# A change to a kernel

A Trainium2 kernel in raw Bass. Each change is traced through the code before it is run; then its result is given, and at the end why.

## The inputs

From the reference program:

~~~python
D_MODEL = 1024
BATCH = 1
SEQ = 1024
DEPTH = 1
HEAD_DIM = 64
N_HEADS = 4
BRANCH_W = N_HEADS * HEAD_DIM
N_BRANCH = 4
Q_BLOCK = 128
CMP_BLOCK = 32
SEL_BLOCK = 64
SEL_TOPK = 16
NSA_WINDOW = 512
SWA_WINDOW = 128
SWA_KV_HEADS = 2
RET_CHUNK = 128
RMS_EPS = 1e-6
LN_EPS = 1e-5
NEG_INF = -1e30
TINY = 1e-30
FORCED_SCORE = 1e4
IN_WIDTHS = (
    BRANCH_W, 6 * HEAD_DIM, 3 * N_HEADS, BRANCH_W,
    BRANCH_W, SWA_KV_HEADS * HEAD_DIM, SWA_KV_HEADS * HEAD_DIM, BRANCH_W,
    BRANCH_W, BRANCH_W, BRANCH_W, BRANCH_W,
    BRANCH_W, BRANCH_W, BRANCH_W, BRANCH_W,
)
IN_W = sum(IN_WIDTHS)
IN_OFFSETS = tuple(int(v) for v in np.cumsum(IN_WIDTHS)[:-1])
D_MIX = D_MODEL
D_CONF = D_MIX // 4
D_ATT = D_MIX // 4
D_SC = D_MIX // 4
D_POOL = D_MIX - D_CONF - D_ATT - D_SC
N_ATT_HEADS = D_ATT // HEAD_DIM
CONF_KERNEL = 31
SC_KERNEL = 3
POOL_WINDOWS = (2, 4, 8, 16)
N_POOL_GROUPS = len(POOL_WINDOWS)
POOL_GROUP_DIM = D_POOL // N_POOL_GROUPS
D_FF = 4 * D_MODEL
def setup_inputs(seed=0):
    out = dict(first_inputs(seed))
    for name, value in second_inputs(seed + 1).items():
        if name != "x":
            out[name + "_2"] = value
    return out
def setup_inputs(seed=0):
    import zlib
    import numpy as np
    out = dict(_drawn_inputs(seed))
    spreads = {}
    factors = {'b_ada': 3.53,
     'norm_g': 3.641,
     'cmp_pos': 8.0,
     'sink': 200.0,
     'b_forget_2': 8.0,
     'conf_ln_g_2': 3.643,
     'conf_ln_b_2': 21.35,
     'pool_scale_2': 2.775,
     'g_ple_pre_2': 5.764}
    for name, (base, spread) in spreads.items():
        noise = np.random.default_rng([zlib.crc32(name.encode()), seed]).standard_normal(out[name].shape)
        drawn = base * np.exp(spread * noise) if base else spread * noise
        out[name] = jnp.asarray(drawn.astype(out[name].dtype))
    for name, factor in factors.items():
        out[name] = (out[name] * factor).astype(out[name].dtype)
    return out
~~~

## The kernel

This version passes the check below. Parts that the changes do not touch are left out, as marked.

~~~python
import itertools
from contextlib import ExitStack
import numpy as np
import concourse.bass as bass
from concourse import mybir
ALU = mybir.AluOpType
ACT = mybir.ActivationFunctionType
F32 = mybir.dt.float32
F32R = mybir.dt.float32r
BF16 = mybir.dt.bfloat16
I32 = mybir.dt.int32
AX = mybir.AxisListType.X
P = 128
S = 1024
D = 1024
NC = D // P
NB = S // P
H = 4
DH = 64
BW = H * DH
HALF = 512
FF = 4 * D
NCMP = S // 32
# ... lines 24 to 26 left out
QSCALE = DH ** -0.5
# ... lines 28 to 35 left out
UPS = FF // P // NEIGHTH
# ... lines 37 to 68 left out
def dense_part_events(names):
    return [("dense", INDEX[n], part) for n in names for part in range(PARTS[BLOCKS[INDEX[n]][0]])]
def last_part(ev):
    return ev[2] == PARTS[BLOCKS[ev[1]][0]] - 1
# ... lines 73 to 84 stand in the diff
    total = sum(weight(ev) for ev in steps)
    out, done, passed = [], 0, 0.0
    for n, ev in enumerate(dense):
        out.append(ev)
        while done < len(steps) and passed + weight(steps[done]) / 2 <= (n + 1) * total / len(dense):
            passed += weight(steps[done])
            out.append(steps[done])
            done += 1
    return out + steps[done:]
# ... lines 94 to 102 left out
def pieces(p):
    return -(-pair(p)[4] // 4)
# ... lines 105 to 118 stand in the diff
    last = first + n - 1
    def split(p, q):
        return ([("ksplit", p)] if p <= last and p in KSPLITS else []) + ([("qsplit", q)] if q <= last else [])
# ... lines 122 to 132 left out
    for p in range(first, last + 1):
        score, bias = scored(p + 2, 0)
        out += split(p + 2, p + 3) + [("turn_p", p, 0, 0)] + score + [("turn_p", p, 1, 0), ("frow", p)]
        out += ([("exp", p + 1)] if p < last else []) + bias
        factor = [("factor", p + 1)] if p < last else []
        if pieces(p) > 1:
            score, bias = scored(p + 2, 1)
# ... lines 140 to 158 left out
def opened(events, a, b):
    first, second = dense_part_events([a]), dense_part_events([b])
    at = events.index(first[0])
    rest = [ev for ev in events if ev not in first and ev not in second]
    pair = []
    for i, ev in enumerate(first):
# ... lines 165 to 175 left out
    at = events.index(g0[0])
# ... lines 177 to 185 left out
def list_timeline():
    def merge_names(br):
# ... lines 188 to 194 stand in the diff
    tl += proj[:middle] + [("gate_mod",)] + proj[middle:]
    ret = [("ret", n) for n in range(NB + 1)] + [("retnorm",)]
    proj = proj_events("B")
    tl += proj[:1] + [("gate_sum",)] + spread(proj[1:], ret)
    tl += z_events("D")
# ... lines 200 to 206 stand in the diff
                 [ev for s in range(5)
                  for ev in [("cmp", s)] + (soft_opening(U_SEL) if s == 2 else []) + [("pause",), ("pause",)]]
                 + soft_events(U_SEL, NSEL + NWIN))
    tl += z_events("A")
    tl += dense_part_events(merge_names("A"))
# ... lines 212 to 225 left out
    after = PARTS["F"]
# ... lines 227 to 241 left out
        tl = opened(tl, a, b)
# ... lines 243 to 246 left out
    for ev in TIMELINE:
# ... lines 248 to 258 left out
TILE = number_tiles()
# ... lines 260 to 265 left out
    at, out = 0, {}
# ... lines 267 to 272 left out
TABLES, NTABLE = table_layout()
EARLY = TABLES["strict"][0]
ADA_PARTS = [[(0, 2), (2, 4), (4, 6), (6, 7), (7, 8)], [(0, 2), (2, 4), (4, 6), (6, 8)]]
VECS = {}
# ... lines 277 to 286 left out
def build(nc, xT, pT, wstream, wada, vecs, tables, rtables, cw1, cw2, wpw, wpool, out):
    with ExitStack() as ctx:
        base = 16512
        K = 256
        def at(name, kib, shape, dt=F32):
            return nc.alloc_sbuf_tensor_at(name, shape, dt, offset=base + int(kib * 1024))
        def psum(name, shape):
            return ctx.enter_context(nc.psum_tensor(name, shape, F32))
        def sem(name):
            return ctx.enter_context(nc.semaphore(name))
# ... lines 297 to 312 left out
        cb = at("cb", 121, [P, S])
        wsum = at("wsum", 125, [P, S])
        cu = at("cu", 129, [P, 2, S])
        ytok = at("ytok", 137, [P, NB, BW])
        yfm = at("yfm", 137, [P, 2, S])
        zs2 = [at("zs2%d" % i, 137 + 4 * i, [P, S]) for i in range(2)]
        sbuf = [at("sbuf%d" % i, 145 + 4 * i, [P, S]) for i in range(2)]
        pbuf = [at("pbuf%d" % i, 153 + 4 * i, [P, S]) for i in range(2)]
        sq8 = at("sq8", 145, [P, NB, BW])
# ... lines 322 to 330 stand in the diff
        brk = at("brk", 169, [P, 2, S])
        brv = at("brv", 177, [P, 2, NB, P])
# ... lines 333 to 350 left out
        su = at("su", 88, [P, S])
        sx = at("sx", 92, [P, S])
# ... lines 353 to 369 left out
        nmx = small("nmx", [P, 4])
# ... lines 371 to 376 left out
        ci = small("ci", [P, NB, 4])
# ... lines 378 to 381 left out
        frow = at("frow", small_at[0], [P, P])
# ... lines 383 to 386 left out
        wpls = at("wpls", 165, [P, 2, P])
        def t_(name, a=0, n=None):
            o, w = TABLES[name]
            return tab[:, o + a:o + (w if n is None else a + n)]
        def v_(name, a=0, n=None):
            o, w = VECS[name]
# ... lines 393 to 403 stand in the diff
        x_summed, x_row = sem("x_summed"), sem("x_row")
        x_in = [sem("x_in%d" % half) for half in range(2)]
        ada_in = [[sem("ada_in%d%d" % (i, part)) for part in range((5, 4, 2)[i])] for i in range(3)]
# ... lines 407 to 435 stand in the diff
        pe_order = sem("pe_order")
        kh_done, kl_done, qh_done, ql_done, ada_acc, s_fac = (
            sem(n) for n in ("kh_done", "kl_done", "qh_done", "ql_done", "ada_acc", "s_fac"))
        k_mirrored = sem("k_mirrored")
        g_scaled, g_sig, e_done = (sem(n) for n in ("g_scaled", "g_sig", "e_done"))
        nrow, m_rstd, m_row, x_shifted = (sem(n) for n in ("nrow", "m_rstd", "m_row", "x_shifted"))
# ... lines 442 to 444 left out
        def wait_evacuated(eng, name, extra=0):
            g = TILE[name] + extra
            eng.wait_ge(slot_free[g % 2], g // 2 + 1)
        def wait_tile(eng, g):
            eng.wait_ge(tile_done, g + 1)
        def wait_split(eng, v, k):
            eng.wait_ge(x_lo if k % 2 else x_lo2, 4 * v + k // 2 + 1)
        def wait_all_split(eng, v):
            wait_split(eng, v, 6)
            wait_split(eng, v, 7)
# ... lines 455 to 460 stand in the diff
                    4: last_tile(INDEX["x7"]), 5: last_tile(INDEX["u%d_%d" % (NEIGHTH - 1, UPS - 1)])}
        def operand_version(name):
# ... lines 463 to 465 left out
        def flat(t):
            a = t[:]
            return a.rearrange("p a b -> p (a b)") if len(a.shape) == 3 else a
# ... lines 469 to 490 left out
        def _(sp):
# ... lines 492 to 506 left out
            sp.dma_start(tab[:, EARLY:NTABLE], tables[:, EARLY:NTABLE]).then_inc(tab_in, 16)
            sp.dma_start(rtab[:], rtables).then_inc(rtab_in, 16)
            for half in range(2):
                sp.dma_start(ada2[half][:], wada[2][:, :, half * HALF:(half + 1) * HALF]).then_inc(ada_in[2][half], 16)
            for ev in TIMELINE:
# ... lines 512 to 518 stand in the diff
                    for n in range(NC):
                        wait_split(sp, 1, n)
                        sp.dma_start(mm[:, n, :], xT[:, n, :]).then_inc(xres_in[n], 16)
                elif ev == ("dense", INDEX["Ecb1"], 4):
                    for n in range(NC):
                        sp.wait_ge(chunk_ready, n + 1)
                        sp.dma_start(res_dram[:, n, :], mm[:, n, :]).then_inc(res_out, 16)
# ... lines 526 to 545 left out
        def _(pe):
            mm_ = nc.tensor.matmul
# ... lines 548 to 746 left out
            def factor_rows(p):
                pe.wait_ge(s_fac, p + 1)
                pe.wait_ge(s_norm, p)
                for a in range(2):
                    at_ = 2 * (p % 2) + a
# ... lines 752 to 754 left out
            def values(p, c):
# ... lines 756 to 766 left out
            def forget_row(p, a):
                t = pair(p)[1]
                if (t, a) == (0, 0):
                    pe.wait_ge(f_ci, 1)
                    wait_evacuated(pe, "Ef")
                pe.wait_ge(s_biased, 2 * PIECE0[p])
                pe.wait_ge(f_cb, 2 * t + a)
                h = 2 * t + a
                for half in range(2):
# ... lines 776 to 824 stand in the diff
                    pe.wait_ge(c_pos, 1)
                    zts = [acmp[j * DH:(j + 1) * DH, :].rearrange("d (c l) -> d l c", l=32) for j in range(2)]
                    for l in range(32):
                        for j, zt in enumerate(zts):
                            o = mm_(psb[j][0:DH, 0:NCMP], cw1s[j * DH:(j + 1) * DH, l, :], zt[:, l, :],
# ... lines 830 to 836 left out
                elif s == 2:
# ... lines 838 to 840 left out
                    for first in (0, 2):
                        if first:
                            ordered(o)
                        for i in range(NB):
                            for h in (first, 3 - first):
                                r0 = DH * (h % 2)
# ... lines 847 to 891 left out
            for ev in TIMELINE:
# ... lines 893 to 910 left out
                elif ev[0] == "turn_p":
                    turn_p(*ev[1:])
                elif ev[0] == "frow":
                    factor_rows(ev[1])
                elif ev[0] == "values":
# ... lines 916 to 923 stand in the diff
                    forget_prep(ev[1])
                elif ev[0] == "norm2":
                    column_sum(1, ((pbuf[0], sq_added, 6), (sbuf[1], sq_done, 8)))
                    column_sum(2, ((acc2, tq_added, 6), (sqr2[1], tq_done, 8)), 1)
# ... lines 928 to 973 left out
                elif ev[0] == "poolpw":
                    t = ev[1]
                    pe.wait_ge(pl_done, t + 1)
                    pe.wait_ge(pw_in, 32)
# ... lines 978 to 984 stand in the diff
        def _(act):
# ... lines 986 to 1016 left out
            def evacuate(b):
# ... lines 1018 to 1026 left out
                elif name[0] in "DBCAE" and name[1] in "qk" and name[2:] in ("0", "1"):
# ... lines 1028 to 1031 left out
                    nc.scalar.activation(dst, slot[g % 2][:], ACT.Copy,
                                         scale=QSCALE if q else 1.0).then_inc(slot_free[g % 2], 1)
# ... lines 1034 to 1036 left out
                elif name[0] in "DBCAE" and name[1] in "vg":
                    br, t = name[0], int(name[2])
                    rows = NGATE if name[1] == "g" else P
                    wait_tile(act, g)
                    if br == "B":
                        wait_tile(act, TILE["turned Dv%d" % t])
                    elif br == "C" and t == 0:
                        wait_evacuated(act, "Dm7", 1)
                    elif br == "C":
                        act.wait_ge(s_scores, PIECE0[U_SEL])
                    elif br == "A" and t == 0:
# ... lines 1048 to 1053 stand in the diff
                        wait_all_split(act, 2)
                    nc.scalar.activation(zs[t][0:rows, :], slot[g % 2][0:rows, :],
                                         ACT.Sigmoid if name[1] == "g" else ACT.Copy).then_inc(slot_free[g % 2], 1)
# ... lines 1057 to 1078 left out
                elif name[0] == "o":
# ... lines 1080 to 1084 left out
                    nc.scalar.activation((acc2 if n == 0 else sqr2[n % 2])[:], mm[:, n, :], ACT.Square,
                                         scale=v_("final_g", n, 1)).then_inc(tq_done, 1)
# ... lines 1087 to 1140 left out
            def exponentials(p):
                ph, t, i, lo, nb = pair(p)
                act.wait_ge(s_negmax, p + 1)
                for a in range(2):
# ... lines 1145 to 1151 stand in the diff
            def turned_p(p, a, c):
                act.wait_ge(s_out, PIECE0[p] + c)
# ... lines 1154 to 1176 stand in the diff
                if n % 4 == 0:
                    act.wait_ge(x_in[n // 4], 16)
                if n >= 4:
                    act.wait_ge(x_summed, n - 3)
                nc.scalar.activation((sbuf + pbuf)[n % 4][:], mm[:, n, :], ACT.Square).then_inc(pq_done, 1)
            act.wait_ge(x_summed, NC)
            nc.scalar.activation(sbuf[0][0:1, :], ps4[0:1, :], ACT.Copy).then_inc(x_row, 1)
            std(0)
            split_weights(0)
            for ev in TIMELINE:
# ... lines 1187 to 1196 left out
                elif ev[0] in ("ytrans", "ymul"):
                    br, n = ev[1], ev[2]
                    r = BRANCHES.index(br)
# ... lines 1200 to 1206 stand in the diff
                elif ev[0] == "retnorm":
                    act.wait_ge(r_var, 1)
                    nc.scalar.activation(st32[:, 2, :], st32[:, 1, :], ACT.Sqrt, bias=t_("eps5"),
                                         scale=1.0 / DH).then_inc(r_sq, 1)
                elif ev[0] == "row":
                    p, a = ev[1:]
                    act.wait_ge(f_bc, 2 * pair(p)[1] + a + 1)
# ... lines 1214 to 1228 left out
                elif ev[0] == "ksplit":
# ... lines 1230 to 1234 left out
                    else:
                        act.wait_ge(k_mirrored, 32 if ph == "SWA" else 64)
                        act.wait_ge(y_lo, 2 if ph == "SWA" else 6)
                    if p:
# ... lines 1239 to 1246 stand in the diff
                        nc.scalar.activation(hsil[:, 0:NCMP], psb[0][0:DH, 0:NCMP], ACT.Silu).then_inc(c_hs, 1)
                        nc.scalar.activation(hsil[:, NCMP:].rearrange("p (a c) -> p a c", a=4),
                                             psb[1][0:DH, 0:NCMP].unsqueeze(1).to_broadcast([DH, 4, NCMP]), ACT.Silu
                                             ).then_inc(c_hs, 1)
                        act.wait_ge(c_kv, 1)
                        nc.scalar.activation(kct[:], ps6[:, 0:NCMP], ACT.Copy).then_inc(c_kvs, 1)
                        nc.scalar.activation(vc4[:], ps7[:, 0:DH], ACT.Copy).then_inc(c_kvs, 1)
                    elif ev[1] == 2:
                        act.wait_ge(c_sb, 1)
                        nc.scalar.activation(sbuf[0][:], sbuf[0][:], ACT.Exp).then_inc(c_e, 1)
# ... lines 1257 to 1263 stand in the diff
                    nc.scalar.activation(flat(ci), ps7[:, 0:4 * NB], ACT.Copy).then_inc(f_ci, 1)
                elif ev[0] == "norm1":
# ... lines 1266 to 1340 left out
        def _(pool):
# ... lines 1342 to 1364 left out
            def link(ins):
                chain[0] += 1
                ins.then_inc(pool_chain, 1)
                pool.wait_ge(pool_chain, chain[0])
# ... lines 1369 to 1383 left out
            for ev in TIMELINE:
# ... lines 1385 to 1422 left out
                elif ev[0] == "qsplit":
                    p = ev[1]
                    _, t, i = pair(p)[:3]
# ... lines 1426 to 1428 left out
                elif ev[0] == "ret" and 1 <= ev[1] < NB:
# ... lines 1430 to 1434 left out
                        pool.wait_ge(napplied, 1)
                    if n >= 2:
# ... lines 1437 to 1468 stand in the diff
                        split_wide(int(ev[0] != "norm1"), n, n, mm[:, n, :])
                elif ev[0] == "norm2":
# ... lines 1471 to 1491 left out
        def _(dve):
            v = nc.vector
            chain = [0]
            def link(ins):
                chain[0] += 1
                ins.then_inc(dve_chain, 1)
                dve.wait_ge(dve_chain, chain[0])
# ... lines 1499 to 1649 left out
            def bias(p, c):
# ... lines 1651 to 1654 left out
                if p >= 2:
                    dve.wait_ge(s_pt, turn_index(p - 2, 1, min(c, pieces(p - 2) - 1)) + 1)
                for a in range(2):
                    dst = ring[p % 2][:, a, b0 * P:b0 * P + w]
                    if ph == "FGT":
                        if c == 0:
                            dve.wait_ge(f_cb, 2 * t + 2)
                        ins = v.scalar_tensor_tensor(out=dst, in0=psb[a][:, 0:w],
# ... lines 1663 to 1668 stand in the diff
                    ins.then_inc(s_biased, 1)
                if c == pieces(p) - 1:
                    at_ = 2 * (p % 2)
                    nm = nmx[:, at_:at_ + 2]
                    dve.wait_ge(s_biased, 2 * PIECE0[p + 1])
# ... lines 1674 to 1678 left out
            def factor(p):
                ph, t, i, lo, nb = pair(p)
                at_ = 2 * (p % 2)
# ... lines 1682 to 1694 left out
            def outputs(p):
                ph, t, i, lo, nb = pair(p)
                y = yfm[:, t, i * P:(i + 1) * P]
                dve.wait_ge(s_out, PIECE0[p + 1])
                if p == U_SWA:
                    wait_tile(dve, TILE["yD1"])
                dve.wait_ge(s_rowsb, p + 1)
                if ph in ("SEL", "WIN"):
                    link(v.tensor_tensor(frow[:], ps7[:, 0:P], frow[:], ALU.mult))
# ... lines 1704 to 1734 stand in the diff
                    if n == 0:
                        dve.wait_ge(rtab_in, 16)
# ... lines 1737 to 1774 left out
            def compress(s):
# ... lines 1776 to 1780 left out
                elif s == 2:
# ... lines 1782 to 1798 left out
                    wait_evacuated(dve, "turned Ag1")
                    link(v.tensor_tensor(st32[:, 2, :].rearrange("p (h i) -> p h i", h=H),
                                         st32[:, 2, :].rearrange("p (h i) -> p h i", h=H),
# ... lines 1802 to 1808 stand in the diff
                            i = 4 * a + g
                            part = cmp_banks[g].rearrange("p (a t q) -> p a t q", a=2, t=2)[:, a, :, :]
                            ins = v.tensor_copy(yfm[:, :, i * P:(i + 1) * P], part)
# ... lines 1812 to 1839 left out
            v.tensor_tensor(gmul[:], gmul[:], v_("norm_g"), ALU.mult).then_inc(mod_done, 1)
            for ev in TIMELINE:
                if ev[0] == "dense":
                    if ev[2] == 7 and BLOCKS[ev[1]][1][0] == "g":
                        scale_gate(BLOCKS[ev[1]][1])
                    if last_part(ev):
# ... lines 1846 to 1852 stand in the diff
                    br, n = ev[1], ev[2]
                    g = TILE["y%s%d" % (br, n)]
                    wait_tile(dve, g)
                    wait_evacuated(dve, "%sz%d" % (br, n))
# ... lines 1857 to 1875 left out
                elif ev[0] == "bias":
                    bias(ev[1], ev[2])
                elif ev[0] == "factor":
# ... lines 1879 to 1886 stand in the diff
                    pooled(ev[1], ev[2])
                elif ev[0] == "conv":
                    t, k = ev[1], ev[2]
                    w = v_("dw", 31 * t + k, 1)
# ... lines 1891 to 1948 left out
                elif ev[0] in ("norm3", "norm4"):
                    k = 3 if ev[0] == "norm3" else 5
                    post, pre = ("g_mix_post", "g_mlp_pre") if k == 3 else ("g_mlp_post", "g_ple_pre")
                    row, first = rstd(k), 8 * (4 if k == 3 else 5)
# ... lines 1953 to 1970 left out
                elif ev[0] == "poolpw":
# ... lines 1972 to 1978 stand in the diff
                elif ev == ("conf", 0):
                    dve.wait_ge(m_mean, 1)
                    for t in range(2):
                        v.scalar_tensor_tensor(out=cacc[:, t, :], in0=ps4[:], scalar=-1.0 / BW, in1=cacc[:, t, :],
                                               op0=ALU.mult, op1=ALU.add).then_inc(m_cent, 1)
# ... lines 1984 to 1996 left out
def tables():
# ... lines 1998 to 2014 left out
    dist = (i // NCMP) * P + p - 32 * (i % NCMP) - 31
# ... lines 2016 to 2061 left out
        elif name[0] in "ox":
# ... lines 2063 to 2098 left out
    o, _ = VECS["bf"]
# ... lines 2100 to 2134 left out
~~~

## The check

Each version is built for the chip and then run in the instruction-level simulator with its race detector on. The run must end, and the outputs must be finite and agree with the reference within bounds. A version can fail by a data race, a semaphore race, a deadlock, NaN or inf, wrong values, a read of memory that it has not written, or a refusal by the build. The simulator fills memory that was never written with NaN and refuses most reads of bytes that still belong to an earlier tile.

## Change 1, to the kernel above

~~~diff
--- before.py
+++ after.py
@@ -73,12 +73,10 @@
 def weight(ev):
     if ev[0] == "gap":
         return ev[1]
-    if ev[0] in ("scores", "bias", "exp", "factor", "frow", "turn_p", "values", "qsplit", "ksplit"):
+    if ev[0] in ("scores", "bias", "exp", "factor", "frow", "turn_p", "values", "qsplit", "ksplit", "kpv", "kz", "kr"):
         return 0.0
     if ev[0] == "cmp":
         return 1.0
-    if ev[0] == "stick" and ev[1] < NSTICK:
-        return 1.0 + (HALF - stick_q0(ev[1])) / P
     return {"pause": 2.5, "row": 0.7, "fprep": 1.0, "poolpw": 1.0}.get(ev[0], 2.0)
 NTAPS_EARLY = 28
 def spread(dense, steps):
@@ -105,14 +103,22 @@
 PIECE0 = [int(v) for v in np.cumsum([0] + [pieces(p) for p in range(NPAIR)])]
 def piece(p, c):
     return 4 * c, min(4, pair(p)[4] - 4 * c)
-NRET, NSTICK, NSWA, NSEL, NWIN, NFGT = NB, H * 12, 16, 16, 16, 16
+NRET, NSTICK, NSWA, NSEL, NWIN, NFGT = NB, (H // 2) * 12, 16, 16, 16, 16
 U_SWA, U_SEL, U_WIN, U_FGT = 0, 16, 32, 48
-STICK = [(h, half, j) for h in range(H) for half in range(2) for j in range(4 * half + 3, -1, -1)]
+STICK = [(t, half, j) for t in range(H // 2) for half in range(2) for j in range(4 * half + 3, -1, -1)]
 STICK_DIAG = [j * P >= half * HALF for _, half, j in STICK]
 DIAG_COUNT = [int(v) for v in np.cumsum(STICK_DIAG)]
+CARRY_COUNT = [int(v) for v in np.cumsum([j < 4 * half + 3 for _, half, j in STICK])]
 def stick_q0(s):
     _, half, j = STICK[s]
     return max(0, j * P - half * HALF)
+def stick_events():
+    out = []
+    for s in range(NSTICK + 2):
+        gap = ("gap", 2.0 - 1.2 * (HALF - stick_q0(s)) / HALF if s < NSTICK else 1.0)
+        out += ([("kpv", s - 2), gap] if s >= 2 else []) + ([("kz", s), gap] if s < NSTICK else [])
+        out += [("kr", s), gap] if s <= NSTICK else []
+    return out
 def soft_opening(first):
     return [("ksplit", first), ("qsplit", first), ("qsplit", first + 1)]
 def soft_events(first, n):
@@ -188,7 +194,7 @@
         return [br + "m%d" % n for n in range(NC)]
     def z_events(br):
         ev = dense_part_events([br + "z0", br + "z1"])
-        return ev + [("ymul" if br in "BA" else "ytrans", br, n) for n in range(2)]
+        return ev + [("ymul" if br in "BCA" else "ytrans", br, n) for n in range(2)]
     tl = [("norm1",)]
     proj = proj_events("D")
     middle = proj.index(("dense", INDEX["Dq1"], 0))
@@ -200,7 +206,7 @@
     tl += spread(dense_part_events(merge_names("D")), soft_opening(U_SWA) + [("gap", 3.0)] + soft_events(U_SWA, NSWA))
     tl += proj_events("C")
     tl += z_events("B")
-    tl += spread(dense_part_events(merge_names("B")), [("stick", s) for s in range(NSTICK + 3)])
+    tl += spread(dense_part_events(merge_names("B")), stick_events())
     tl += proj_events("A")
     tl += z_events("C")
     tl += spread(dense_part_events(merge_names("C")),
@@ -322,9 +328,11 @@
         sring = [sbuf[0], sbuf[1], pbuf[0]]
         ptr = at("ptr", 157, [P, 2, HALF])
         ring = [at("ring0", 145, [P, 2, HALF]), at("ring1", 149, [P, 2, S])]
-        skt = [at("skt%d" % i, 145 + 2 * i, [P, HALF]) for i in range(4)]
-        ska = [at("ska%d" % i, 153 + 2 * i, [P, HALF]) for i in range(2)]
-        skl = [at("skl%d" % i, 157 + 2 * i, [P, HALF]) for i in range(2)]
+        skt = [at("skt%d" % i, 145 + 4 * i, [P, 2, HALF]) for i in range(2)]
+        skhi = at("skhi", 153, [P, 2, HALF], F32R)
+        sklo = at("sklo", 157, [P, 2, HALF], F32R)
+        skl = at("skl", 190, [P, 2, HALF])
+        tri_r = at("tri_r", 185, [P, P], F32R)
         cw1s = at("cw1s", 153, [P, 32, DH])
         tbuf = [at("tbuf0", 153, [P, S]), at("tbuf1", 157, [P, S])]
         brq = at("brq", 161, [P, 2, S])
@@ -393,11 +401,11 @@
             return vec[:, o + a:o + (w if n is None else a + n)]
         slot = [psum("slot%d" % i, [P, S]) for i in range(2)]
         ps4 = psum("ps4", [P, S])
-        ps6 = psum("ps6", [P, HALF])
-        ps7 = psum("ps7", [P, HALF])
+        ps67 = psum("ps67", [P, S])
+        ps6, ps7 = ps67[:, 0:HALF], ps67[:, HALF:S]
         psb = [ps4[:, 0:HALF], ps4[:, HALF:S]]
-        skz = [psb[0], psb[1], ps6]
-        cmp_banks = [psb[0], psb[1], ps6[:], ps7[:]]
+        skz = [bank[:].rearrange("p (a q) -> p a q", a=2) for bank in (ps4, ps67)]
+        cmp_banks = [psb[0], psb[1], ps6, ps7]
         res_dram = nc.dram_tensor("res_dram", [P, NC, S], F32, kind="Internal").ap()
         small_in, tab_in, raw_in, raw1_in, rtab_in = (
             sem(n) for n in ("small_in", "tab_in", "raw_in", "raw1_in", "rtab_in"))
@@ -407,29 +415,30 @@
         xres_in = [sem("xres_in%d" % n) for n in range(NC)]
         cmp_in, res_out, res_in, p_in, pw_in, out_done = (
             sem(n) for n in ("cmp_in", "res_out", "res_in", "p_in", "pw_in", "out_done"))
-        x_lo2, pq_done, pq_used, tq_done, tq_added, n2_t, res_odd, turned = (
-            sem(n) for n in ("x_lo2", "pq_done", "pq_used", "tq_done", "tq_added", "n2_t", "res_odd", "turned"))
+        x_lo2, pq_done, pq_used, tq_done, tq_added, n2_t, res_odd = (
+            sem(n) for n in ("x_lo2", "pq_done", "pq_used", "tq_done", "tq_added", "n2_t", "res_odd"))
         w_hi, w_lo, tile_done = sem("w_hi"), sem("w_lo"), sem("tile_done")
         slot_free = [sem("slot_free0"), sem("slot_free1")]
         x_hi, x_lo, x_src = sem("x_hi"), sem("x_lo"), sem("x_src")
         y_src, y_hi, y_lo = sem("y_src"), sem("y_hi"), sem("y_lo")
         u_src, u_hi, u_lo = sem("u_src"), sem("u_hi"), sem("u_lo")
-        prod_done, sum_done = sem("prod_done"), sem("sum_done")
+        sum_done = sem("sum_done")
         csil_done, mod_mm, mod_done, masks_done = sem("csil_done"), sem("mod_mm"), sem("mod_done"), sem("masks_done")
         chunk_ready, sq_done, sq_added, nsum, nstd, nrstd = (
             sem(n) for n in ("chunk_ready", "sq_done", "sq_added", "nsum", "nstd", "nrstd"))
         dve_chain, act_chain, pool_chain = sem("dve_chain"), sem("act_chain"), sem("pool_chain")
-        s_scores, s_biased, s_negmax, s_exp, s_pt, s_ptsb, s_out, s_norm, s_esk = (
-            sem(n) for n in ("s_scores", "s_biased", "s_negmax", "s_exp", "s_pt", "s_ptsb", "s_out", "s_norm", "s_esk"))
+        s_scores, s_biased, s_negmax, s_exp, s_pt, s_ptsb, s_out, s_norm = (
+            sem(n) for n in ("s_scores", "s_biased", "s_negmax", "s_exp", "s_pt", "s_ptsb", "s_out", "s_norm"))
         s_row, s_rowsb = sem("s_row"), sem("s_rowsb")
         r_s, r_st, r_qx, r_state, r_o, r_y, r_sq, r_var, ret_done = (
             sem(n) for n in ("r_s", "r_st", "r_qx", "r_state", "r_o", "r_y", "r_sq", "r_var", "ret_done"))
         k_z, k_abs, k_log, k_sp, k_sum, k_r, k_a, k_mask, k_o, k_y = (
             sem(n) for n in ("k_z", "k_abs", "k_log", "k_sp", "k_sum", "k_r", "k_a", "k_mask", "k_o", "k_y"))
+        k_hi, k_lo, k_neg, dist_in = sem("k_hi"), sem("k_lo"), sem("k_neg"), sem("dist_in")
         c_pos, c_h, c_hs, c_kv, c_kvs, c_s, c_sb, c_e, c_p, c_t, c_tb, c_o, c_y = (
             sem("c_%s" % n) for n in ("pos", "h", "hs", "kv", "kvs", "s", "sb", "e", "p", "t", "tb", "o", "y"))
-        f_x, f_abs, f_log, f_c, f_ct, f_ci, f_bc, f_cb = (
-            sem("f_%s" % n) for n in ("x", "abs", "log", "c", "ct", "ci", "bc", "cb"))
+        f_abs, f_log, f_c, f_ct, f_ci, f_bc, f_cb = (
+            sem("f_%s" % n) for n in ("abs", "log", "c", "ct", "ci", "bc", "cb"))
         conf_done, m_mean, m_cent, m_sq, m_var, m_std, m_hat, m_silu, m_pw, m_pool, m_pool_in, sc_done, pl_in, pl_done = (
             sem(n) for n in ("conf_done", "m_mean", "m_cent", "m_sq", "m_var", "m_std", "m_hat", "m_silu", "m_pw",
                              "m_pool", "m_pool_in", "sc_done", "pl_in", "pl_done"))
@@ -455,6 +464,7 @@
         def wait_residual(eng, k, n):
             eng.wait_ge(res_odd if n % 2 else res_added, 4 * k + n // 2 + 1)
         wide_row = t_("dist")
+        ska = t_("dist").rearrange("p (a q) -> p a q", a=2)
         ct = tab[:, TABLES["strict"][0]:TABLES["strict"][0] + S]
         windows = (wsum, zs[0])
         LAST_USE = {1: last_tile(INDEX["Am7"]), 2: last_tile(INDEX["o7"]), 3: last_tile(INDEX["Esb1"]),
@@ -512,7 +522,8 @@
                 if ev[0] == "dense" and ev[2] == 2 and 1 < ev[1] + 1 < nblocks:
                     load_weights(ev[1] + 1)
                 elif ev == ("cmp", 0):
-                    sp.wait_ge(k_y, H)
+                    sp.wait_ge(k_y, NSTICK)
+                    sp.dma_start(wide_row, tables[:, TABLES["dist"][0]:NTABLE]).then_inc(dist_in, 16)
                     sp.dma_start(cw1s[:], cw1).then_inc(cmp_in, 16)
                     sp.dma_start(cw2s[:], cw2).then_inc(cmp_in, 16)
                 elif ev == ("dense", INDEX["o0"], 3):
@@ -776,49 +787,47 @@
                     o = mm_(psb[half], t_("ident")[0:4, h:h + 1].to_broadcast([4, P]),
                             ct[0:4, half * HALF:(half + 1) * HALF], start=True, stop=True)
                 o.then_inc(f_bc, 1)
-            def stick(s):
-                if s < NSTICK:
-                    h, half, j = STICK[s]
-                    c0 = stick_q0(s)
-                    r0 = DH * (h % 2)
-                    if s == 0:
-                        wait_evacuated(pe, "Ck1")
-                        wait_evacuated(pe, "Ck0")
-                        wait_evacuated(pe, "turned Cv1")
-                        pe.wait_ge(s_norm, NSWA)
-                    if s >= 3:
-                        pe.wait_ge(k_a, s - 2)
-                    mm_(skz[s % 3][:, c0:HALF], brk[r0:r0 + DH, h // 2, j * P:(j + 1) * P],
-                        brq[r0:r0 + DH, h // 2, half * HALF + c0:(half + 1) * HALF],
-                        start=True, stop=True).then_inc(k_z, 1)
-                if 2 <= s < NSTICK + 2:
-                    m = s - 2
-                    h, half, j = STICK[m]
-                    c0 = stick_q0(m)
-                    first = j == 4 * half + 3
-                    pe.wait_ge(k_sp, m + 1)
-                    o = mm_(skz[m % 3][:, c0:HALF], t_("tri"), skt[m % 4][:, c0:HALF], start=False, stop=first,
-                            skip_group_check=True)
-                    if not first:
-                        pe.wait_ge(k_sum, m)
-                        o = mm_(skz[m % 3][:, c0:HALF], t_("negones"), skl[m % 2][:, c0:HALF], start=False,
-                                stop=True, skip_group_check=True)
-                    o.then_inc(k_r, 1)
-                if s >= 3:
-                    m = s - 3
-                    h, half, j = STICK[m]
-                    c0 = stick_q0(m)
-                    pe.wait_ge(k_a, m + 1)
-                    pe.wait_ge(k_mask, DIAG_COUNT[m])
-                    if half == 0 and j == 3 and h >= 1:
-                        pe.wait_ge(k_y, h)
-                    for i in range(c0 // P, 4):
-                        qb = 4 * half + i
-                        o = mm_(ps7[:, qb * DH:(qb + 1) * DH], ska[m % 2][:, i * P:(i + 1) * P],
-                                brv[:, h // 2, j, DH * (h % 2):DH * (h % 2) + DH],
-                                start=(half == 0 and j == 3 and i == 3), stop=(half == 1 and j == 0 and i == 3),
+            def stick_scores(m):
+                t, half, j = STICK[m]
+                c0 = stick_q0(m)
+                if m == 0:
+                    wait_evacuated(pe, "Ck1")
+                    wait_evacuated(pe, "Ck0")
+                    wait_evacuated(pe, "turned Cv1")
+                    pe.wait_ge(s_norm, NSWA)
+                if m >= 2:
+                    pe.wait_ge(k_y, m - 1)
+                for a in range(2):
+                    r = slice(a * DH, a * DH + DH)
+                    o = mm_(skz[m % 2][:, a, c0:HALF], brk[r, t, j * P:(j + 1) * P],
+                            brq[r, t, half * HALF + c0:(half + 1) * HALF], start=True, stop=True)
+                o.then_inc(k_z, 1)
+            def stick_sums(m):
+                _, half, j = STICK[m]
+                c0 = stick_q0(m)
+                pe.wait_ge(k_sp, m + 1)
+                if j < 4 * half + 3:
+                    pe.wait_ge(k_sum, m)
+                    for a in range(2):
+                        o = mm_(skz[m % 2][:, a, c0:HALF], t_("negones"), skl[:, a, c0:HALF], start=False, stop=False,
                                 skip_group_check=True)
-                    o.then_inc(k_o, 1)
+                    o.then_inc(k_neg, 1)
+                pe.wait_ge(k_hi, m + 2)
+                pe.wait_ge(k_lo, m + 1)
+                for x in (skhi, sklo):
+                    for a in range(2):
+                        o = mm_(skz[m % 2][:, a, c0:HALF], tri_r[:], x[:, a, c0:HALF], start=False, stop=x is sklo,
+                                skip_group_check=True)
+                o.then_inc(k_r, 1)
+            def stick_outputs(m):
+                t, half, j = STICK[m]
+                c0 = stick_q0(m)
+                pe.wait_ge(k_a, m + 1)
+                pe.wait_ge(k_mask, DIAG_COUNT[m])
+                for a in range(2):
+                    r = slice(a * DH, a * DH + DH)
+                    o = mm_(skz[m % 2][r, 0, c0:HALF], brv[:, t, j, r], ska[:, a, c0:HALF], start=True, stop=True)
+                o.then_inc(k_o, 1)
             def compress(s):
                 if s == 0:
                     pe.wait_ge(cmp_in, 32)
@@ -916,8 +925,12 @@
                     values(ev[1], ev[2])
                 elif ev[0] == "row":
                     forget_row(ev[1], ev[2])
-                elif ev[0] == "stick":
-                    stick(ev[1])
+                elif ev[0] == "kz":
+                    stick_scores(ev[1])
+                elif ev[0] == "kr" and ev[1] >= 1:
+                    stick_sums(ev[1] - 1)
+                elif ev[0] == "kpv":
+                    stick_outputs(ev[1])
                 elif ev[0] == "cmp":
                     compress(ev[1])
                 elif ev[0] == "fprep":
@@ -978,7 +991,7 @@
                     if t:
                         pe.wait_ge(m_pool_in, 2)
                     for half, bank in enumerate((ps6, ps7)):
-                        o = mm_(bank[:], wpls[:, t, :], (sx, su)[t][:, half * HALF:(half + 1) * HALF],
+                        o = mm_(bank, wpls[:, t, :], (sx, su)[t][:, half * HALF:(half + 1) * HALF],
                                 start=True, stop=True)
                     o.then_inc(m_pool, 1)
         @block.scalar
@@ -1048,6 +1061,7 @@
                         act.wait_ge(sum_done, 8)
                     elif br == "A":
                         act.wait_ge(y_lo, 4)
+                        act.wait_ge(k_sum, NSTICK)
                     elif br == "E" and t == 0:
                         wait_evacuated(act, "Eca1")
                     elif br == "E":
@@ -1145,7 +1159,7 @@
                     at_ = 2 * (p % 2) + a
                     if ph == "SWA":
                         nc.scalar.activation(esk[:, at_:at_ + 1], v_("sink", 2 * t + a, 1), ACT.Exp,
-                                             bias=nmx[:, at_:at_ + 1]).then_inc(s_esk, 1)
+                                             bias=nmx[:, at_:at_ + 1])
                     r = ring[p % 2][:, a, 0:nb * P]
                     nc.scalar.activation(r, r, ACT.Exp, bias=nmx[:, at_:at_ + 1],
                                          accum_out=den[:, at_:at_ + 1]).then_inc(s_exp, 1)
@@ -1154,23 +1168,26 @@
                 act.wait_ge(s_pt, turn_index(p, a, c) + 1)
                 w = piece(p, c)[1] * P
                 nc.scalar.activation(ptr[:, a, 0:w], ps6[:, 0:w], ACT.Copy).then_inc(s_ptsb, 1)
-            def stick(s):
-                if s == 0:
+            def stick_logs(m):
+                if m == 0:
                     act.preload_act_table_set("natural_log_exp_and_others")
-                if 2 <= s < NSTICK + 2:
-                    m = s - 2
-                    c0 = stick_q0(m)
-                    act.wait_ge(k_r, m + 1)
-                    if m >= 2:
-                        act.wait_ge(k_o, m - 1)
-                    nc.scalar.activation(ska[m % 2][:, c0:HALF], skz[m % 3][:, c0:HALF], ACT.Exp).then_inc(k_a, 1)
-                if s < NSTICK:
-                    c0 = stick_q0(s)
-                    t = skt[s % 4][:, c0:HALF]
-                    act.wait_ge(k_abs, s + 1)
-                    nc.scalar.activation(t, t, ACT.Exp, scale=-1.0).then_inc(act_chain, 1)
-                    act.wait_ge(act_chain, s + 1)
-                    nc.scalar.activation(t, t, ACT.Ln, bias=1.0).then_inc(k_log, 1)
+                t = skt[m % 2][:, :, stick_q0(m):HALF]
+                act.wait_ge(k_abs, m + 1)
+                nc.scalar.activation(t, t, ACT.Exp, scale=-1.0).then_inc(act_chain, 1)
+                act.wait_ge(act_chain, m + 1)
+                nc.scalar.activation(t, t, ACT.Ln, bias=1.0).then_inc(k_log, 1)
+            def stick_weights(m):
+                c0 = stick_q0(m)
+                act.wait_ge(k_r, m + 1)
+                if m >= 1:
+                    act.wait_ge(k_o, m)
+                nc.scalar.activation(ska[:, :, c0:HALF], skz[m % 2][:, :, c0:HALF], ACT.Exp).then_inc(k_a, 1)
+            def stick_high(m):
+                c0 = stick_q0(m)
+                if m == 0:
+                    nc.scalar.activation(tri_r[:], t_("tri"), ACT.Copy).then_inc(k_hi, 1)
+                act.wait_ge(k_sp, m + 1)
+                nc.scalar.activation(skhi[:, :, c0:HALF], skt[m % 2][:, :, c0:HALF], ACT.Copy).then_inc(k_hi, 1)
             act.wait_ge(small_in, 32)
             nc.scalar.activation(csil[:], v_("c"), ACT.Silu).then_inc(csil_done, 1)
             for n in range(NC):
@@ -1200,7 +1217,7 @@
                     if ev[0] == "ytrans":
                         wait_evacuated(act, "y%s%d" % (br, n))
                     else:
-                        act.wait_ge(y_src, 2 * "BA".index(br) + n + 1)
+                        act.wait_ge(y_src, 2 * "BCA".index(br) + n + 1)
                     if r:
                         wait_tile(act, last_tile(INDEX[BRANCHES[r - 1] + "m7"]))
                     nc.scalar.activation(yhi[:, n, :], zs[n][:], ACT.Copy).then_inc(y_hi, 1)
@@ -1239,8 +1256,13 @@
                         act.wait_ge(s_scores, PIECE0[p])
                     nc.scalar.activation((khif if ph == "FGT" else khi)[:], brk[:, t, :], ACT.Copy
                                          ).then_inc(kh_done, 1)
-                elif ev[0] == "stick":
-                    stick(ev[1])
+                elif ev[0] == "kz":
+                    stick_logs(ev[1])
+                elif ev[0] == "kr":
+                    if ev[1] >= 1:
+                        stick_weights(ev[1] - 1)
+                    if ev[1] < NSTICK:
+                        stick_high(ev[1])
                 elif ev[0] == "cmp":
                     if ev[1] == 1:
                         act.wait_ge(c_h, 1)
@@ -1257,7 +1279,7 @@
                     elif ev[1] == 3:
                         for half in range(2):
                             act.wait_ge(c_t, half + 1)
-                            nc.scalar.activation(pbuf[1][:, half * HALF:(half + 1) * HALF], ps6[:], ACT.Copy
+                            nc.scalar.activation(pbuf[1][:, half * HALF:(half + 1) * HALF], ps6, ACT.Copy
                                                  ).then_inc(c_tb, 1)
                 elif ev[0] == "fprep":
                     act.wait_ge(f_ct, 1)
@@ -1437,32 +1459,26 @@
                         pool.wait_ge(r_o, n - 1)
                     tt(pbuf[n % 2][:, 0:2 * P].rearrange("p (t q) -> p t q", t=2), dq[:, :, n * P:(n + 1) * P],
                        xi, ALU.mult).then_inc(r_qx, 1)
-                elif ev[0] == "stick":
-                    m = ev[1] - 2
-                    if 0 <= m < NSTICK and STICK_DIAG[m]:
-                        c0 = stick_q0(m)
+                elif ev[0] == "kr" and ev[1] >= 1:
+                    m = ev[1] - 1
+                    _, half, j = STICK[m]
+                    c0 = stick_q0(m)
+                    if m == 0:
+                        pool.wait_ge(s_norm, NSWA)
+                        pool.wait_ge(y_lo, 4)
+                    else:
+                        pool.wait_ge(k_sum, m)
+                    pool.wait_ge(k_sp, m + 1)
+                    if CARRY_COUNT[m]:
+                        pool.wait_ge(k_neg, CARRY_COUNT[m])
+                    if j == 4 * half + 3:
+                        link(nc.gpsimd.memset(skl[:], 0.0))
+                    tt(skl[:, :, c0:HALF], skl[:, :, c0:HALF], skt[m % 2][:, :, c0:HALF], ALU.add).then_inc(k_sum, 1)
+                    if STICK_DIAG[m]:
                         pool.wait_ge(k_a, m + 1)
-                        blk = ska[m % 2][:, c0:c0 + P]
+                        blk = ska[:, :, c0:c0 + P]
                         nc.gpsimd.affine_select(out=blk, in_=blk, compare_op=ALU.is_gt, fill=0.0, base=0,
-                                                pattern=[[1, P]], channel_multiplier=-1).then_inc(k_mask, 1)
-                    m = ev[1] - 1
-                    if 0 <= m < NSTICK:
-                        h, half, j = STICK[m]
-                        c0 = stick_q0(m)
-                        pool.wait_ge(k_sp, m + 1)
-                        if j == 4 * half + 3:
-                            if m:
-                                pool.wait_ge(k_r, m)
-                                pool.wait_ge(k_sum, m)
-                            else:
-                                pool.wait_ge(s_norm, NSWA)
-                            link(nc.gpsimd.memset(skl[0][:], 0.0))
-                            link(nc.gpsimd.memset(skl[1][:], 0.0))
-                        elif m:
-                            pool.wait_ge(k_r, m)
-                            pool.wait_ge(k_sum, m)
-                        tt(skl[(m + 1) % 2][:, c0:HALF], skl[m % 2][:, c0:HALF], skt[m % 4][:, c0:HALF],
-                           ALU.add).then_inc(k_sum, 1)
+                                                pattern=[[0, 2], [1, P]], channel_multiplier=-1).then_inc(k_mask, 1)
                 elif ev[0] in ("norm1", "split_merged"):
                     split_weights(INDEX["Dv1" if ev[0] == "norm1" else "o1"])
                     for n in range(NC):
@@ -1663,6 +1679,8 @@
                                                      scalar=ci[:, i, 2 * t + a:2 * t + a + 1],
                                                      in1=cbs[a][:, b0 * P:b0 * P + w], op0=ALU.add, op1=ALU.subtract)
                     else:
+                        if p == U_SEL:
+                            dve.wait_ge(dist_in, 16)
                         o = (NB - 1 - i + lo + b0) * P
                         ins = v.scalar_tensor_tensor(out=dst, in0=t_("dist", o, w), scalar=SLOPES[2 * t + a],
                                                      in1=psb[a][:, 0:w], op0=ALU.mult, op1=ALU.add)
@@ -1704,31 +1722,41 @@
                     v.tensor_tensor(y, frow[:], y, ALU.add).then_inc(s_norm, 1)
                 else:
                     v.tensor_tensor(y, ps7[:, 0:P], frow[:], ALU.mult).then_inc(s_norm, 1)
-            def stick(s):
-                if s < NSTICK:
-                    c0 = stick_q0(s)
-                    dve.wait_ge(k_z, s + 1)
-                    if s >= 4:
-                        dve.wait_ge(k_r, s - 3)
-                        dve.wait_ge(k_sum, s - 3)
-                    v.tensor_scalar(skt[s % 4][:, c0:HALF].bitcast(I32), skz[s % 3][:, c0:HALF].bitcast(I32),
-                                    0x7FFFFFFF, None, ALU.bitwise_and).then_inc(k_abs, 1)
-                if 1 <= s <= NSTICK:
-                    m = s - 1
-                    c0 = stick_q0(m)
-                    t = skt[m % 4]
-                    dve.wait_ge(k_log, m + 1)
-                    ins = v.scalar_tensor_tensor(out=t[:, c0:HALF], in0=skz[m % 3][:, c0:HALF], scalar=0.0,
-                                                 in1=t[:, c0:HALF], op0=ALU.max, op1=ALU.add)
-                    if STICK_DIAG[m]:
-                        link(ins)
-                        ins = v.tensor_tensor(t[:, c0:c0 + P], t[:, c0:c0 + P], t_("strict"), ALU.mult)
-                    ins.then_inc(k_sp, 1)
-                if s >= 3 and STICK[s - 3][1:] == (1, 0):
-                    h = STICK[s - 3][0]
-                    dve.wait_ge(k_o, s - 2)
-                    v.tensor_copy(ytok[:, :, h * DH:(h + 1) * DH],
-                                  ps7[:].rearrange("p (b d) -> p b d", b=NB)).then_inc(k_y, 1)
+            def stick_abs(m):
+                c0 = stick_q0(m)
+                dve.wait_ge(k_z, m + 1)
+                if m == 0:
+                    dve.wait_ge(y_src, 2)
+                    link(v.memset(flat(yfm), 0.0))
+                if m >= 2:
+                    dve.wait_ge(k_hi, m)
+                    dve.wait_ge(k_sum, m - 1)
+                v.tensor_scalar(skt[m % 2][:, :, c0:HALF].bitcast(I32), skz[m % 2][:, :, c0:HALF].bitcast(I32),
+                                0x7FFFFFFF, None, ALU.bitwise_and).then_inc(k_abs, 1)
+            def stick_softplus(m):
+                c0 = stick_q0(m)
+                t = skt[m % 2]
+                dve.wait_ge(k_log, m + 1)
+                ins = v.scalar_tensor_tensor(out=t[:, :, c0:HALF], in0=skz[m % 2][:, :, c0:HALF], scalar=0.0,
+                                             in1=t[:, :, c0:HALF], op0=ALU.max, op1=ALU.add)
+                if STICK_DIAG[m]:
+                    link(ins)
+                    ins = v.tensor_tensor(t[:, :, c0:c0 + P], t[:, :, c0:c0 + P],
+                                          t_("strict").unsqueeze(1).to_broadcast([P, 2, P]), ALU.mult)
+                ins.then_inc(k_sp, 1)
+                dve.wait_ge(k_hi, m + 2)
+                if m >= 1:
+                    dve.wait_ge(k_r, m)
+                v.tensor_tensor(sklo[:, :, c0:HALF], t[:, :, c0:HALF], skhi[:, :, c0:HALF].bitcast(F32), ALU.subtract
+                                ).then_inc(k_lo, 1)
+            def stick_add(m):
+                t, half, j = STICK[m]
+                c0 = stick_q0(m)
+                y = yfm[:, t, half * HALF + c0:(half + 1) * HALF]
+                dve.wait_ge(k_o, m + 1)
+                if m:
+                    dve.wait_ge(k_y, m)
+                v.tensor_tensor(y, skz[m % 2][:, 0, c0:HALF], y, ALU.add).then_inc(k_y, 1)
             def retention(n):
                 if n < NB:
                     dve.wait_ge(r_s, n + 1)
@@ -1802,7 +1830,7 @@
                                          gates[:].rearrange("p i (h k) -> p h i k", k=3)[:, :, :, 0], ALU.mult))
                     v.tensor_tensor(s3, s3, wide_(st32[:, 2, :]), ALU.mult).then_inc(c_p, 1)
                 elif s == 4:
-                    wait_tile(dve, TILE["yC1"])
+                    dve.wait_ge(y_src, 4)
                     dve.wait_ge(c_o, 1)
                     for g in range(4):
                         for a in range(2):
@@ -1846,7 +1874,10 @@
                         evacuate(ev[1])
                 elif ev[0] == "ymul":
                     br, n = ev[1], ev[2]
-                    dve.wait_ge(s_norm, NSWA if br == "B" else U_FGT)
+                    if br == "C":
+                        dve.wait_ge(k_y, NSTICK)
+                    else:
+                        dve.wait_ge(s_norm, NSWA if br == "B" else U_FGT)
                     wait_evacuated(dve, "%sz%d" % (br, n))
                     v.tensor_tensor(zs[n][:], yfm[:, n, :], zs[n][:], ALU.mult).then_inc(y_src, 1)
                 elif ev[0] == "ytrans":
@@ -1879,8 +1910,12 @@
                     factor(ev[1])
                 elif ev[0] == "values" and ev[2] == pieces(ev[1]) - 1:
                     outputs(ev[1])
-                elif ev[0] == "stick":
-                    stick(ev[1])
+                elif ev[0] == "kz":
+                    stick_abs(ev[1])
+                elif ev[0] == "kr" and ev[1] < NSTICK:
+                    stick_softplus(ev[1])
+                elif ev[0] == "kpv":
+                    stick_add(ev[1])
                 elif ev[0] == "cmp":
                     compress(ev[1])
                 elif ev[0] == "pool":
@@ -1972,7 +2007,7 @@
                     t = ev[1]
                     dve.wait_ge(m_pool, t + 1)
                     for half, bank in enumerate((ps6, ps7)):
-                        v.tensor_scalar((sx, su)[t][:, half * HALF:(half + 1) * HALF], bank[:], v_("pool_scale", t, 1),
+                        v.tensor_scalar((sx, su)[t][:, half * HALF:(half + 1) * HALF], bank, v_("pool_scale", t, 1),
                                         None, ALU.mult).then_inc(m_pool_in, 1)
                     dve.wait_ge(m_pool_in, 2 * t + 2)
                     v.tensor_copy(token[:, 0:1], token[:, 1:2]).then_inc(mix_src, 1)
~~~

### Trace

1. The hunks, in order.
 - `weight`: kpv/kz/kr weigh 0. `NSTICK` goes from 48 to 24, `STICK` is indexed by head pair t, and `CARRY_COUNT` and `stick_events` are new.
 - `z_events`: C becomes `ymul`.
 - Buffers: `skt` is 2 x 4 KiB at 145, `skhi` at 153, `sklo` at 157, `skl` at 190, `tri_r` at 185 (512 B). `ska` lies over the "dist" table.
 - PSUM: ps6 and ps7 become halves of `ps67`; `skz` is two two-bank views.
 - Semaphores: turned, prod_done, s_esk, f_x out; k_hi, k_lo, k_neg, dist_in in.
 - SP reloads dist. The PE, ACT, Pool and DVE stick code is rewritten.
 - C's output moves to `yfm` with `y_src` counts. The Ag1 path gains `k_sum`. Bias at `U_SEL` waits `dist_in`. `bank[:]` becomes `bank`.

2. Schedule. For each s the order is kpv(s-2), kz(s), kr(s). STICK has 2*(4+8)=24 entries. PE runs outputs(s-2), scores(s), sums(s-1). DVE runs add(s-2), abs(s), softplus(s). ACT runs logs(s), weights(s-1), high(s). Pool runs sum and mask of s-1.

3. Can the first trips deadlock?
 - s=0: scores(0) raises k_z to 1; abs, logs, softplus give k_sp=1. ACT copies tri_r (k_hi=1), then high(0) (k_hi=2). DVE waits k_hi 2 and gives k_lo=1.
 - s=1: scores(1) has no k_y wait. sums(0) needs k_sp 1, k_hi 2, k_lo 1, all from s=0, and gives k_r=1. ACT weights(0) needs k_r 1. high(1) needs k_sp 2, which DVE gives before its own wait for k_hi 3.
 - s=2: outputs(0) needs k_a 1 and k_mask 1, which Pool gives at kr(1). DVE add(0) gives k_y=1, and scores(2) waits k_y 1. Every wait points backward.

4. A middle trip, m=5 (t=0, half=1, j=6, c0=256). sums(5) waits k_sum 5, so Pool sum(4) has completed. Pool sum(4) is the opening j=7: CARRY_COUNT[4]=3, so it waits k_neg 3 before its memset, after the last carry read of the earlier half. For m=5 Pool waits k_neg 4, which is the carry read of m=5 itself, before adding. Is that circular? PE issues the negones matmul on k_sp 6 and k_sum 5 only, so it is not. The memset covers columns below c0, so a later, wider carry read finds written zeros.

5. The end. s=24: kpv(22) and kr(24), where sums(23), weights(23) and Pool sum(23) run while `stick_high` and `stick_softplus` are guarded by `< NSTICK`. s=25: kpv(23). k_y ends at 24, which SP and the C `ymul` await.

6. Buffer reuse. skt[m%2] is rewritten by abs(m): readers are ACT high(m-2) (k_hi m), Pool sum(m-2) (k_sum m-1) and the DVE subtract, whose k_lo leads through k_r, k_a, k_o to add(m-2), which DVE waited on. skhi is rewritten by high(m) after weights(m-1) waited k_r m, so sums(m-1) has read it. sklo waits k_r m explicitly. ska is rewritten after k_o m, and the mask of the earlier tile precedes that through k_mask. Each case has a wait.

7. PSUM collisions. skz[m%2] goes: scores, DVE abs and softplus reads (k_sp), sums, ACT exp (k_a), outputs, DVE add (k_y), scores(m+2). Each handover has a wait. Scores for a=0 and a=1 use different row tiles but different banks. Outputs share bank 0 of the pair on partitions 0-63 and 64-127, different quadrants. The Trainium skill's PSUM page clears `has_written` per bank and quadrant, so both `start=True` are harmless. The sums use `start=False` on columns whose bits the scores set.

8. Same-engine hazards. The diagonal softplus is linked before the strict multiply. The subtract reads t after k_hi m+2, which itself follows k_sp. add(m) waits k_y m for its running sum. The memset of yfm is linked. Pool's memset is linked and its sum waits k_sum m. No read-after-write is left to issue order.

9. Numerics. The output is brv^T times ska, giving head dimension at partition 64a+d and query on columns: exactly the yfm layout of a head pair. Columns below c0 keep the zeros of the memset. The affine select keeps q-p>0 with step 0 over a. tri is split exactly if its entries are 0 or -1; the high and low parts together keep nearly the fp32 value. skhi, sklo and tri_r are all written as F32R, so the matmul operands agree in type.

10. ska over dist. SWA bias reads of dist end before s_norm 16, which PE awaits before scores(0). Bias slices run up to (NB-1-i+i+1)*P = 1024, so a width of 1024 suits the two halves of 512. The reload follows k_y 24, hence the last PE read. The DVE read waits `dist_in` 16. The DMA shape needs dist to be the last table; the layout lines are left out.

11. skl at 190. Its Pool start waits y_lo 4 and the Ag1 evacuation waits k_sum 24, which suggests it shares zs[1]; the zs address is left out. That wait also covers the last skt read; k_y does not imply k_sum 24. Later ACT work follows it, and cmp work depends on projections evacuated there. cw1s over 153-161 needs only the skhi and sklo reads to be over, and k_y 24 implies k_r 24. tri_r begins where brv ends (177+8=185).

12. yfm and y_src. B raises y_src to 2 and the memset waits that. C raises it to 4; ACT indexes "BCA" as 3,4 and A as 5,6. cmp 4 waits y_src 4 before overwriting yfm. Other y_src users, if any, are in left-out lines and unchanged.

13. Removed semaphores lose increments only; no printed wait on them is deleted. Four go and four come, so the count holds. The 3-D DVE and ACT views spanning two banks use full 4-byte elements. Pool touches only SBUF. PSUM stays at 8 banks.

14. Weighing. No printed line leaves an unordered access, a cyclic wait or a wrong index. The riskiest access is ska over the dist table together with its reload, closed by k_y 24 before the DMA and `dist_in` before the `U_SEL` bias. Remaining doubt lies in unseen addresses near 185 and 190 and in the table order. The forecast is that the version passes.

Verdict before the run: it passes the check (chance of passing: 77 in 100).

### Result

The version passed the check. It also gave the right result on a Trainium2 chip.

## Why change 1 passed

A near version failed with a data race:

~~~text
RaceCondition: Single-core race (core 0)
READ(yfm_71) without proper synchronization with prior op WRITE(yfm_71) which is DVE instruction #361, but this READ is only synchronized with DVE instructions through #360.
Prior Instruction I-18024 : DVE TensorTensor wait:S[k_o]>=23 out=[dt.float32@yfm_71_set+1536:[[2048, 128], [1, 512]]] in=[dt.float32@ps4_set:[[1024, 128], [1, 512]], dt.float32@yfm_71_set+1536:[[2048, 128], [1, 512]]] op=AluOpType.add  update:S[k_y]++1
[cut]
~~~

From that version to this one:

~~~diff
--- before.py
+++ after.py
@@ -1755,4 +1755,6 @@
                 y = yfm[:, t, half * HALF + c0:(half + 1) * HALF]
                 dve.wait_ge(k_o, m + 1)
+                if m:
+                    dve.wait_ge(k_y, m)
                 v.tensor_tensor(y, skz[m % 2][:, 0, c0:HALF], y, ALU.add).then_inc(k_y, 1)
             def retention(n):
~~~

The easiest place to break is the running sum in `stick_add`. It reads `y` and writes it back, and within a half the next trip reads those columns again on the same engine.

The rule comes from the message and from the Trainium skill's VectorE page: program order and the DRAIN do not make a same-engine read-after-write safe; a semaphore does. Here `if m:` / `dve.wait_ge(k_y, m)` supplies it.

The near version lacks those two lines. Its prior write waits `S[k_o]>=23`, so it is add(22): t=1, half=1, j=1, offset 1024+512=1536, PSUM source `ps4`. The cut message does not name the reader. It is likely add(23), which reads the same 512 columns.

The code explains why only the end failed. For m up to 22, abs(m+1) stands between add(m-1) and add(m). It waits `k_z` m+2, which scores(m+1) raises only after `pe.wait_ge(k_y, m)`. That chain already proves add(m-1) complete. There is no kz(24), and `kr` 24 runs no `stick_softplus`, so add(23) has only `k_o` 24, which does not imply `k_y` 23. The added wait closes that last pair.

The skill page measured stale tails after such pairs on trn2. The near version on a chip: not run.

The trace in hindsight. The forecast was right. Step 8 decided it: "add(m) waits k_y m for its running sum" is the line whose absence failed the near version. The step did not find that only m=23 needs it. Step 14 ranked `ska` over the dist table as riskiest; its waits hold as recounted.

Step 9 rested on unseen values of `tri`, step 10 on the table order, step 11 on the unseen address of `zs[1]`. The passing simulator run and the right result on the chip show that these places did not break either run.

To carry over. When a software-pipelined loop accumulates in SBUF on VectorE, check the read-after-write wait separately for the final trips, where the interleaved stages that carried the ordering no longer run.
